# A change to a kernel

A Trainium2 kernel in raw Bass. Each change is traced through the code before it is run; then its result is given, and at the end why.

## The inputs

From the reference program:

~~~python
D_MODEL = 1024
BATCH = 1
SEQ = 512
DEPTH = 1
PLE_DIM = 256
MIX_WIDTH = D_MODEL
ATTN_WIDTH = MIX_WIDTH // 2
SGU_WIDTH = MIX_WIDTH - ATTN_WIDTH
HEAD_DIM = 64
N_ATTN_HEADS = ATTN_WIDTH // HEAD_DIM
N_SGU_GROUPS = 4
SGU_GROUP_DIM = SGU_WIDTH // N_SGU_GROUPS
SGU_CHUNK = 128
DILATION_PAIRS = ((128, 1), (512, 4), (2048, 16))
QBLK = 128
D_FF = ((8 * D_MODEL + 3 * 256 - 1) // (3 * 256)) * 256
PROJ_COLS = 3 * ATTN_WIDTH + 2 * SGU_WIDTH
EPS = 1e-6
NEG = -1e30
DEPTH_2 = 2
N_MIXERS = 2
N_A_LAYERS = (DEPTH_2 + 1) // 2
N_B_LAYERS = DEPTH_2 // 2
Q_BLOCK = 128
SB_HEADS = 16
SB_HEAD_DIM = D_MODEL // SB_HEADS
DSA_HEADS = 16
DSA_LATENT = 128
DSA_V_DIM = D_MODEL // DSA_HEADS
IDX_HEADS = 8
IDX_DIM = 64
TOPK_MAX = 256
DSA_IN = DSA_HEADS * DSA_LATENT + DSA_LATENT + IDX_HEADS * IDX_DIM + IDX_DIM + IDX_HEADS
NUM_BUCKETS = 32
MAX_DISTANCE = 128
FFN_DIM = 2816
CONV_W = 3
RMS_EPS = 1e-6
NEG_2 = -1e30
_drawn_inputs = setup_inputs
def setup_inputs(seed=0):
    out = dict(first_inputs(seed))
    for name, value in second_inputs(seed + 1).items():
        if name != "x":
            out[name + "_2"] = value
    return out
def setup_inputs(seed=0):
    import zlib
    import numpy as np
    out = dict(_drawn_inputs(seed))
    spreads = {}
    factors = {'sgu_ln_g': 3.478,
     'sgu_ln_b': 6.822,
     'b_pe_gate': 8.0,
     'ada_b_2': 6.372,
     'norm_mix_2': 6.356,
     'norm_ffn_2': 4.896,
     'dsa_q_norm_2': 8.0,
     'dsa_k_norm_2': 8.0,
     'rel_bias_2': 5.067,
     'ffn_conv_b_2': 8.0}
    for name, (base, spread) in spreads.items():
        noise = np.random.default_rng([zlib.crc32(name.encode()), seed]).standard_normal(out[name].shape)
        drawn = base * np.exp(spread * noise) if base else spread * noise
        out[name] = __import__('jax').numpy.asarray(drawn.astype(out[name].dtype))
    for name, factor in factors.items():
        out[name] = (out[name] * factor).astype(out[name].dtype)
    return out
~~~

## The kernel

This version passes the check below. Parts that the changes do not touch are left out, as marked.

~~~python
from contextlib import ExitStack
import math
import numpy as np
import concourse.bass as bass
from concourse import mybir
F32 = mybir.dt.float32
F32R = mybir.dt.float32r
BF16 = mybir.dt.bfloat16
U32 = mybir.dt.uint32
ACT = mybir.ActivationFunctionType
ALU = mybir.AluOpType
P = 128
S = 512
D = 1024
DC = D // P
TT = S // P
# ... lines 17 to 19 left out
FF = 2816
FC = FF // P
PLE = 256
B_HEADS, B_HD = 16, 64
D_HEADS, D_LAT, D_V = 16, 128, 64
IDX_HEADS, IDX_DIM = 8, 64
# ... lines 26 to 30 left out
BLOCK = D
RAW = 4
SPLIT = 4
X_PARTS = 4
MOD = 6 * DC
SPAN = 640
ADA_STEP = 8
ADA_TURN = 12
ADA_LAST = (range(68, 71), range(71, 75))
# ... lines 40 to 46 stand in the diff
    START[_name] = _n
    _n += _count
# ... lines 49 to 56 stand in the diff
    FREED[_name] = (_eng, dict(_t))
    _t[_eng] += _count
FREED["end"] = ("act", dict(_t))
SPLITS = [("pre_mix", 8), ("sgu", 4), ("attn", 4), ("pre_ffn", 8), ("down1", FC), ("p", 2), ("pe_gate", 8), ("mix0", 8),
          ("battn", 8), ("ffn0", 8), ("down2", FC), ("mix1", 8), ("dattn", 8), ("ffn1", 8), ("down3", FC)]
SPLIT_AT, _n = {}, 0
for _name, _count in SPLITS:
    SPLIT_AT[_name] = _n
# ... lines 65 to 80 left out
    before = 0
# ... lines 82 to 85 left out
X_AT = {"post_mix": 0, "post_ffn": 8, "pe_gate": 16, "out2": 24, "down2": 32, "out3": 40, "down3": 48}
# ... lines 87 to 96 left out
def two_blocks(nc, x_in, p_in, vecs_in, stream_in, ada_in, consts_in, bias_in, onehot_in, rel_in, wi_in,
               sgu_g_in, sgu_b_in, bs_in, ws_in, c_in, scratch, out):
    ctx = ExitStack()
    def sb(name, shape, dt=F32, stack=None):
        return (stack or ctx).enter_context(nc.sbuf_tensor(name, shape, dt))
    def sem(name):
        return ctx.enter_context(nc.semaphore(name))
    with ctx:
        x = sb("x", [P, DC, S])
        a_hi = sb("a_hi", [P, DC, S], F32R)
        a_lo = sb("a_lo", [P, DC, S], F32R)
        raw = sb("raw", [P, RAW, BLOCK])
        w_hi = sb("w_hi", [P, SPLIT, BLOCK], F32R)
# ... lines 110 to 117 stand in the diff
        vecs = sb("vecs", [P, N_VECS])
        consts = sb("consts", [P, len(CONSTS), P])
        ident_b = sb("ident_b", [P, P], BF16)
        strict_b = sb("strict_b", [P, P], BF16)
        neg_ones_r = sb("neg_ones_r", [P, P], F32R)
        neg_suffix_r = sb("neg_suffix_r", [P, P], F32R)
# ... lines 124 to 144 left out
        with ExitStack() as second:
            probs_t = sb("probs_t", [P, 4, S], F32, second)
            ctx.push(second.pop_all())
        with ExitStack() as first:
            cond = sb("cond", [P, D], F32, first)
        with ExitStack() as second:
            k_lat = sb("k_lat", [P, S], F32, second)
            not_selected = sb("not_selected", [P, TT, S], BF16, second)
# ... lines 153 to 159 stand in the diff
        neg_ones = consts[:, 2, :]
        neg_suffix = consts[:, 3, :]
        upper = consts[:, 4, :]
        causal = consts[:, 5, :]
        strict = consts[:, 6, :]
# ... lines 165 to 169 left out
        def f32(ap):
            return ap.bitcast(F32)
        raw_landed = [sem(f"raw_landed{j}") for j in range(RAW)]
        zeroed = sem("zeroed")
        split_begun = sem("split_begun")
        high_ready = sem("high_ready")
        split_ready = sem("split_ready")
        block_done = sem("block_done")
# ... lines 178 to 187 left out
        scaled_ready, hi_ready, lo_ready, lo_pool_ready = sem("scaled_ready"), sem("hi_ready"), sem("lo_ready"), sem("lo_pool_ready")
        x_ready = sem("x_ready")
# ... lines 190 to 205 left out
        def freed(name, n):
            eng, before = FREED[name]
            if eng == "x":
                return x_ready, X_AT[name] + n
            return banks_free[eng], 4 + before[eng] + n
        def low_done(name, c):
            if name not in POOL_LOWS:
                return lo_ready, LOW_AT[name] + c + 1
            return (lo_pool_ready, POOL_AT[name] + c // 2 + 1) if c % 2 else (lo_ready, LOW_AT[name] + c // 2 + 1)
        def pe_begin(pe, name):
            before = FREED[name][1]
            pe.wait_ge(banks_free["act"], 4 + before["act"])
            pe.wait_ge(banks_free["dve"], 4 + before["dve"])
        def pe_three_passes(pe, o, lhs_hi, lhs_lo, rhs_hi, rhs_lo, start, stop, **kw):
            pe.matmul(o, lhs_hi, rhs_hi, start=start, stop=False, **kw)
            pe.matmul(o, lhs_hi, rhs_lo, start=False, stop=False, **kw)
            return pe.matmul(o, lhs_lo, rhs_hi, start=False, stop=stop, **kw)
        def pe_tile(pe, name, j, i, first_bank=0, norm=None):
# ... lines 224 to 232 left out
            m.then_inc(block_done, 1)
        def pe_tile_pair(pe, name, j, chunks, high, low, start=True, stop=True):
            tiles = [(bank[j + n], (START[name] + j + n) % SPLIT) for n in range(2)]
            for n in range(2):
                pe.wait_ge(split_ready, START[name] + 1 + j + n)
                pe.wait_ge(*freed(name, j + n - 3))
            for k in chunks:
                cols = slice(k * P, (k + 1) * P)
                pe.wait_ge(*high(k))
                for o, s in tiles:
                    pe.matmul(o[:], w_hi[:, s, cols], a_hi[:, k, :], start=start and k == chunks[0], stop=False, skip_group_check=True)
                    pe.matmul(o[:], w_lo[:, s, cols], a_hi[:, k, :], start=False, stop=False, skip_group_check=True)
                pe.wait_ge(*low(k))
                for o, s in tiles:
                    last = stop and k == chunks[-1]
                    m = pe.matmul(o[:], w_hi[:, s, cols], a_lo[:, k, :], start=False, stop=last, skip_group_check=True)
                    if last:
                        m.then_inc(block_done, 1)
        def pe_tiles(pe, name, split=None, norm=None):
            n = COUNT[name]
            pe_begin(pe, name)
            done = 0
            if split == "attn":
                for j in (0, 2):
                    pe_tile_pair(pe, name, j, range(4, 8), lambda k: (hi_ready, SPLIT_AT["sgu"] + k - 3), lambda k: low_done("sgu", k - 4), stop=False)
                    if j == 0:
                        pe_spread(pe, "attn")
                for j in (0, 2):
# ... lines 261 to 267 stand in the diff
            if (n - done) // 4 > 1:
                with pe.Fori(done // 4, n // 4) as r:
                    for j in range(4):
                        pe_tile(pe, name, j, r * 4 + j)
# ... lines 272 to 278 stand in the diff
                    i = 4 * h + b
                    s = (START[name] + i) % SPLIT
                    pe.wait_ge(split_ready, START[name] + i + 1)
                    for t in range(TT):
                        if h and b == 0:
                            pe.wait_ge(*freed(name, t + 1))
                        for k2 in range(2):
# ... lines 286 to 293 stand in the diff
            return (bank[0] if name in ("post_ffn", "mix1") else bank[4])[:, 0:TT]
        def pe_sum_group(pe, name, g):
            size, before = NORM_GROUPS[name][g], sum(NORM_GROUPS[name][:g])
            if size > 1:
                pe.wait_ge(sq_added, ADDED_AT[name] + before + size - g - 1)
# ... lines 299 to 311 left out
        def pe_norm(pe, name, first=0):
# ... lines 313 to 315 left out
        def pe_down(pe, name, n, norm=None):
            def chunk(j, i, start=False):
                hi, lo = (first_hi, first_lo) if start else (a_hi[:, j, :], a_lo[:, j, :])
                s = (START[name] + j) % SPLIT
                pe.wait_ge(split_ready, START[name] + 1 + i)
                pe.wait_ge(lo_ready, LOW_AT[name] + 1 + i)
                for c in (4, 5, 6, 7, 0, 1, 2, 3) if start else range(DC):
                    if start and c == 0:
                        pe_begin(pe, {"down1": "pe_proj", "down2": "qi", "down3": "end"}[name])
                    m = pe_three_passes(pe, bank[c][:], w_hi[:, s, c * P:(c + 1) * P], w_lo[:, s, c * P:(c + 1) * P],
                                        hi, lo, start, False, skip_group_check=True)
# ... lines 327 to 358 left out
        def pe_attention(pe, sems, units, queries, keys, values, probs, mask, evacuated, read="masked"):
            n = len(units)
            for step in range(n + 4):
                if step < n:
                    h, i = units[step]
                    cols = P * (i + 1)
# ... lines 365 to 392 left out
        def dve_attention(v, sems, units, tables, base, low=None, scaled=False):
            for step in range(len(units) + 5):
                if low is not None and step >= 5 and units[step - 5][0] % 2 and units[step - 5][1] == TT - 1:
                    low(v, units[step - 5][0] // 2)
                if step < len(units):
                    u = step
                    h, i = units[u]
                    cols = P * (i + 1)
# ... lines 401 to 405 left out
                if 1 <= step <= len(units):
                    u = step - 1
                    h, i = units[u]
                    cols = P * (i + 1)
# ... lines 410 to 414 left out
        def act_attention(a, sems, units, probs, base, evacuate, scale=None):
            late = scale is not None
            for step in range(len(units) + 3 + late):
                if late and step < len(units):
                    u = step
                    h, i = units[u]
                    cols = P * (i + 1)
# ... lines 422 to 424 left out
                    a.activation(tmp[:, u % 4, 0:cols], bank[u % 3][:, 0:cols], ACT.Copy, scale=scale(h, i)).then_inc(sems["scaled"], 1)
                if late <= step < len(units) + late:
                    u = step - late
                    h, i = units[u]
                    cols = P * (i + 1)
                    a.wait_ge(sems["masked"], u + 1)
                    a.activation(tmp[:, u % 4, 0:cols], tmp[:, u % 4, 0:cols], ACT.Exp, bias=neg_max[:, base + u:base + u + 1],
                                 scale=-1.0, accum_out=den[:, base + u:base + u + 1]).then_inc(sems["exp"], 1)
                if 1 + late <= step <= len(units) + late:
                    u = step - 1 - late
                    h, i = units[u]
                    cols = P * (i + 1)
# ... lines 437 to 439 left out
                    a.activation(probs(u)[:, 0:cols], bank[(3, 5)[u % 2]][:, 0:cols], ACT.Copy).then_inc(sems["copied"], 1)
                if step >= 3 + late:
                    u = step - 3 - late
                    h, i = units[u]
                    if h % 2 and i == TT - 1:
                        a.wait_ge(sems["out"], u + 1)
# ... lines 446 to 556 stand in the diff
                act_square(a, name, c, src)
        def act_square(a, name, c, src):
            g, place, added = square_place(name, c)
            g += GROUP_AT[name]
# ... lines 561 to 574 left out
        def dve_inverse(v, steps, sums, width, rms_done, n):
            mean, r, a, b = (steps[:, k, :] for k in range(1, 5))
            v.tensor_scalar(mean, sums, 1.0 / width, EPS, ALU.mult, ALU.add).then_inc(inverse_step, 1)
# ... lines 578 to 584 left out
            v.scalar_tensor_tensor(mean, b, 1.5, r, ALU.add, ALU.mult).then_inc(inverse_step, 1)
            v.wait_ge(inverse_step, 5 * n + 5)
        def dve_diag(v, name, add=True, wait=True):
# ... lines 588 to 605 left out
        def write_low(e, sem_done, split, c, shift=None, first=0):
# ... lines 607 to 612 left out
        def dve_scale_split(v, name, split, chunks, srcs, gain, shift=None, first=0):
# ... lines 614 to 669 left out
        def _(sp):
            for j in range(X_PARTS):
                part = slice(j * DC // X_PARTS, (j + 1) * DC // X_PARTS)
# ... lines 673 to 689 left out
        def _(pool):
            def split(j, s, b, turn, wait=True):
                pool.wait_ge(raw_landed[j], turn * 16 + 16)
                if wait:
                    pool.wait_ge(block_done, b - (SPLIT - 1))
                pool.sem_inc(split_begun, 1)
                pool.tensor_scalar(w_hi[:, s, :], raw[:, j, :], 1.0, 1.0, ALU.mult, ALU.mult).then_inc(high_ready, 1)
                pool.wait_ge(high_ready, b + 1)
                pool.tensor_tensor(w_lo[:, s, :], raw[:, j, :], f32(w_hi[:, s, :]), ALU.subtract).then_inc(split_ready, 1)
# ... lines 699 to 701 left out
            def split_stream(first, end):
                turns = (end - first) // RAW
                with pool.Fori(0, turns) as r:
                    for j in range(first, first + RAW):
                        split(j % RAW, j % SPLIT, r * RAW + j, r + j // RAW)
                for b in range(first + turns * RAW, end):
                    split(b % RAW, b % SPLIT, b, b // RAW)
            pool.memset(big[64:P, 0:A_HEADS:2, :], 0.0).then_inc(zeroed, 1)
            pool.wait_ge(zeroed, 1)
            pool.memset(big[0:64, 1:A_HEADS:2, :], 0.0).then_inc(zeroed, 1)
            pool.wait_ge(zeroed, 2)
            for b in range(AHEAD):
                split(b, b, b, 0, wait=False)
            pool_lows("pre_mix")
            for b in range(AHEAD, SPLIT):
# ... lines 717 to 737 stand in the diff
            pool_lows("mix1")
            split_stream(START["qi"] + AHEAD, START["gu3"] + AHEAD)
            pool_lows("ffn1")
            split_stream(START["gu3"] + AHEAD, N_BLOCKS)
        @block.tensor
        def _(pe):
            pe.wait_ge(masks_ready, 4)
            pe_norm(pe, "pre_mix")
            pe.wait_ge(onehot_landed, 32)
            big_flat = big[:].rearrange("p c s -> p (c s)")
            for n in range(2):
# ... lines 749 to 755 stand in the diff
            pe.wait_ge(ws_masked, 1)
            for g in range(GROUPS):
                if g == 3:
                    pe.wait_ge(mixed_step, 1)
                for i in range(TT):
# ... lines 761 to 766 left out
            pe.wait_ge(*freed("v", 4))
            pe.wait_ge(mixed_step, 4)
            pe.wait_ge(zeroed, 2)
# ... lines 770 to 780 left out
            pe_tiles(pe, "gu1", "pre_ffn")
# ... lines 782 to 787 left out
            pe.wait_ge(*low_done("p", 1))
            for b in range(2):
                s = (START["pe_proj"] + b) % SPLIT
                pe.wait_ge(split_ready, START["pe_proj"] + b + 1)
                for t in range(4):
                    pe.wait_ge(*freed("pe_proj", 4 * b + t - 3))
                    for k in range(2):
                        o = (2 * t + k) * P
                        m = pe_three_passes(pe, bank[t][:], w_hi[:, s, o:o + P], w_lo[:, s, o:o + P],
                                            a_hi[:, 4 + k, :], a_lo[:, 4 + k, :], k == 0, k == 1)
                    m.then_inc(*((pe_ready, 1) if t < 3 else (block_done, 1)))
                    if b == 0 and t == 1:
# ... lines 800 to 810 stand in the diff
            pe_tiles(pe, "gu2", "ffn0")
            pe_down(pe, "down2", 1, norm="mix1")
            pe_norm(pe, "mix1", 3)
            pe_tiles(pe, "qi", "mix1")
            pe_tiles(pe, "ki")
# ... lines 816 to 821 left out
            def index_scores(n):
                i, h = 1 + n // IDX_HEADS, n % IDX_HEADS
                cols = P * (i + 1)
                if n == 0:
                    pe.wait_ge(*freed("ki", 1))
# ... lines 827 to 875 left out
        def act_tile(a, name, n, b, dst, func=ACT.Copy, **kw):
            a.wait_ge(block_done, b + 1)
            a.activation(dst, bank[n % 4][:], func, **kw).then_inc(banks_free["act"], 1)
        def act_query_pair(a, name, c, scale):
            a.wait_ge(block_done, START[name] + c + 1)
            for half in range(2):
                rows = slice(64 * half, 64 * half + 64)
                m = a.activation(big[rows, 2 * c + half, :], bank[c % 4][rows, :], ACT.Copy, scale=scale)
            m.then_inc(banks_free["act"], 1)
        def ada_load(a, n, m):
            a.dma_start(y_flat[:, m * D:(m + 1) * D], ada_in[bass.ds(n, 1)].rearrange("o p k -> (o p) k")).then_inc(ada_landed[m], 16)
        def act_conv(a, layer):
            phase = "gu2" if layer == 0 else "gu3"
            a.preload_act_table(ACT.Silu)
            def turn(r, split=False):
                for jj in range(2):
                    a.wait_ge(hidden_ready, layer * FC + jj + 1 + 2 * r)
                    for g in range(2):
# ... lines 894 to 896 left out
                        a.activation(tmp[:, n, :], bank[n][:], ACT.Identity, bias=vecs[:, bass.ds(r * 16 + (col + 3), 1)],
                                     scale=vecs[:, bass.ds(r * 16 + (col + 2), 1)]).then_inc(conv_base, 1)
# ... lines 899 to 918 left out
        def _(a):
# ... lines 920 to 990 left out
                        silu_tile(jj, START["gu1"] + 4 * turn + 2 * jj + 1 + 8 * r,
                                  [(r * ADA_TURN + (ADA_STEP + n), n % 4) for n in range(q, q + 3)])
            for jj in range(2):
                silu_tile(jj, START["gu1"] + 2 * (FC - 2 + jj) + 1, [(n, n % 4) for n in ADA_LAST[jj]])
# ... lines 995 to 998 left out
            for k in range(2):
                a.activation(a_hi[:, 4 + k, :], big[:, 22 + k, :], ACT.Copy).then_inc(hi_ready, 1)
# ... lines 1001 to 1003 left out
            for c in range(DC):
                if c % 4 < 3:
                    a.wait_ge(pe_ready, 3 * (c // 4) + c % 4 + 1)
                else:
                    a.wait_ge(block_done, START["pe_proj"] + c // 4 + 1)
                a.activation(big[:, c, :], bank[c % 4][:], ACT.Copy).then_inc(banks_free["act"], 1)
            for c in range(DC):
                a.wait_ge(x_ready, X_AT["post_ffn"] + c + 1)
                a.activation(a_hi[:, c, :], x[:, c, :], ACT.Copy).then_inc(hi_ready, 1)
            for c in range(DC):
                if c >= 4:
                    a.wait_ge(x_ready, X_AT["pe_gate"] + c - 3)
                act_tile(a, "pe_gate", c, START["pe_gate"] + c, tmp[:, c % 4, :], ACT.Sigmoid, bias=vec("b_pe_gate", c))
                if c:
                    act_x_square(a, "mix0", "pe_gate", c - 1)
            act_x_square(a, "mix0", "pe_gate", DC - 1)
# ... lines 1020 to 1038 stand in the diff
            act_x_squares(a, "ffn0", "out2")
            act_rms(a, "ffn0")
            act_high(a, "ffn0", DC, shift=lambda c: mod(0, 3, c))
            act_conv(a, 0)
            act_split_hidden(a, "down2")
# ... lines 1044 to 1047 left out
                act_tile(a, "qi", c, START["qi"] + c, big[:, 16 + c, :])
            a.wait_ge(block_done, START["ki"] + 1)
            a.activation(tmp[0:64, 2, :], bank[0][0:64, :], ACT.Copy)
            a.activation(tmp[64:P, 3, :], bank[0][64:P, :], ACT.Copy).then_inc(banks_free["act"], 1)
            a.wait_ge(wi_ready, 1)
            a.activation(wi[:].rearrange("p t h -> p (t h)"), bank[7][:, 0:TT * IDX_HEADS], ACT.Copy,
                         scale=IDX_HEADS ** -0.5).then_inc(wi_taken, 1)
            def head_square(m):
                b = START["lat"] if m == 0 else START["dq"] + m - 1
                a.wait_ge(block_done, b + 1)
                if m >= 2:
                    a.wait_ge(qsum_ready, m - 1)
                a.activation(tmp[:, m % 2, :], bank[m % 4][:], ACT.Square).then_inc(qsq_ready, 1)
                if m == 0:
                    a.activation(lat_hi[:], bank[0][:], ACT.Copy).then_inc(lat_split, 1)
                a.activation(k_lat[:] if m == 0 else big[:, m - 1, :], bank[m % 4][:], ACT.Copy).then_inc(banks_free["act"], 1)
            def index_relu(n):
                cols = P * (2 + n // IDX_HEADS)
# ... lines 1066 to 1090 left out
            act_attention(a, d_sems, d_units, lambda u: probs_t[:, u % 4, :], n_stat // 2, d_evacuate,
                          scale=lambda h, i: q_rms[:, 1, h * TT + i:h * TT + i + 1])
# ... lines 1093 to 1138 left out
        def dve_residual(v, update, layer, which, ready, n, norm=None):
# ... lines 1140 to 1151 left out
        def _(v):
# ... lines 1153 to 1234 left out
            for k in range(2):
                v.wait_ge(hi_ready, SPLIT_AT["p"] + k + 1)
                v.tensor_tensor(a_lo[:, 4 + k, :], big[:, 22 + k, :], f32(a_hi[:, 4 + k, :]), ALU.subtract).then_inc(lo_ready, 1)
            dve_diag(v, "post_ffn")
            dve_post_norm(v, "post_ffn", 1)
            for c in range(DC):
                v.wait_ge(hi_ready, SPLIT_AT["pe_gate"] + c + 1)
                v.tensor_tensor(a_lo[:, c, :], x[:, c, :], f32(a_hi[:, c, :]), ALU.subtract).then_inc(lo_ready, 1)
            v.wait_ge(ada_copied, 1 + FC // 4)
            v.wait_ge(ada_done, 2 * MOD)
            v.tensor_tensor(mods[:], mods[:], vec("ada_b_2", 0, 2 * MOD), ALU.add).then_inc(mods_ready, 1)
            v.wait_ge(mods_ready, 1)
            for n in range(4):
                layer, which = n // 2, (1, 4)[n % 2]
                name = ("norm_mix_2", "norm_ffn_2")[n % 2]
                at = layer * MOD + which * DC
                v.scalar_tensor_tensor(gains[:, n, :], mods[:, at:at + DC], 1.0, vec(name, layer * DC, DC), ALU.add,
                                       ALU.mult).then_inc(mods_ready, 1)
            for c in range(DC):
                v.wait_ge(*freed("pe_gate", c + 1))
                v.tensor_tensor(tmp[:, c % 4, :], tmp[:, c % 4, :], big[:, c, :], ALU.mult).then_inc(gate_step, 1)
                v.wait_ge(gate_step, c + 1)
                v.tensor_tensor(x[:, c, :], x[:, c, :], tmp[:, c % 4, :], ALU.add).then_inc(x_ready, 1)
                if c:
                    dve_add_square(v, "mix0", c - 1)
            dve_add_square(v, "mix0", DC - 1)
            dve_diag(v, "mix0", add=False)
# ... lines 1262 to 1270 stand in the diff
            dve_conv(v, 0)
            dve_split_hidden(v, "down2")
            dve_residual(v, "down2", 0, 5, lambda c: wait_down(v, 1, c), 8, "mix1")
            dve_diag(v, "mix1", add=False)
            dve_scale_split(v, "mix1", "mix1", DC, lambda c: x[:, c, :], lambda c: gains[:, 2, c:c + 1], lambda c: mod(1, 0, c))
# ... lines 1276 to 1278 left out
            v.tensor_tensor(wi_lo[:].rearrange("p k h -> p (k h)"), wi_raw[:], f32(wi_hi[:]).rearrange("p k h -> p (k h)"),
                            ALU.subtract).then_inc(wi_split, 1)
            v.wait_ge(*low_done("mix1", DC - 1))
            v.memset(tmp[64:P, 2, :], 0.0).then_inc(index_init, 1)
            v.memset(tmp[0:64, 3, :], 0.0).then_inc(index_init, 1)
# ... lines 1284 to 1288 left out
            def index_add(n):
                i, h = 1 + n // IDX_HEADS, n % IDX_HEADS
                cols = P * (i + 1)
# ... lines 1292 to 1297 left out
                v.scalar_tensor_tensor(big[:, 20 + i, 0:cols], probs_t[:, n % 4, 0:cols], wi[:, i, h:h + 1], big[:, 20 + i, 0:cols],
                                       ALU.mult, ALU.add).then_inc(index_added, 1)
            def top_round(n):
                i, turn = 1 + n // (TOPK // 8), n % (TOPK // 8)
                cols = P * (i + 1)
# ... lines 1303 to 1346 left out
    return np.stack([np.asarray(tiles[n], np.float32) for n in CONSTS], axis=1)
# ... lines 1348 to 1363 left out
def tile_blocks(w):
    k, n = w.shape
    return w.reshape(k // P, P, n // P, P).transpose(2, 1, 0, 3).reshape(n // P, P, k)
def token_blocks(w):
    k, n = w.shape
    return w.reshape(k // 256, 2, P, n // S, S).transpose(3, 0, 2, 1, 4).reshape(-1, P, BLOCK)
# ... lines 1370 to 1374 left out
def weight_stream(a):
    w_in, sb_in, dsa = a["w_in"][0], a["sb_w_in_2"][0], a["dsa_w_in_2"][0]
# ... lines 1377 to 1380 left out
    ki = dsa[:, o3:o4]
    parts = {
        "q": tile_blocks(w_in[:, 0:ATT]), "k": tile_blocks(w_in[:, ATT:2 * ATT]), "v": token_blocks(w_in[:, 2 * ATT:3 * ATT]),
        "u": tile_blocks(w_in[:, 3 * ATT:4 * ATT]), "z": token_blocks(w_in[:, 4 * ATT:5 * ATT]),
# ... lines 1385 to 1391 stand in the diff
        "dq": tile_blocks(dsa[:, 0:o1]), "uv": a["dsa_w_uv_2"][0].transpose(1, 0, 2).reshape(1, P, BLOCK),
        "out3": tile_blocks(a["dsa_w_out_2"][0]),
        "gu3": pair_blocks(a["ffn_w_up_2"][1]), "down3": a["ffn_w_down_2"][1].reshape(FC, P, D),
    }
    return np.concatenate([parts[name] for name, _ in PHASES], axis=0)
# ... lines 1397 to 1401 left out
    return np.concatenate(parts, axis=1)
# ... lines 1403 to 1435 left out
~~~

## The check

Each version is built for the chip and then run in the instruction-level simulator with its race detector on. The run must end, and the outputs must be finite and agree with the reference within bounds. A version can fail by a data race, a semaphore race, a deadlock, NaN or inf, wrong values, a read of memory that it has not written, or a refusal by the build. The simulator fills memory that was never written with NaN and refuses most reads of bytes that still belong to an earlier tile.

## Change 1, to the kernel above

~~~diff
--- before.py
+++ after.py
@@ -40,7 +40,7 @@
 AHEAD = 2
 PHASES = [("z", 4), ("u", 4), ("q", 4), ("k", 4), ("v", 4), ("out1", 8), ("gu1", 2 * FC), ("down1", FC),
           ("pe_proj", 2), ("pe_gate", 8),
-          ("bq", 8), ("bk", 8), ("bv", 8), ("out2", 8), ("gu2", 2 * FC), ("down2", FC),
+          ("bv", 8), ("bqk", 16), ("out2", 8), ("gu2", 2 * FC), ("down2", FC),
           ("qi", 4), ("ki", 1), ("lat", 1), ("dq", 16), ("uv", 1), ("out3", 8), ("gu3", 2 * FC), ("down3", FC)]
 START, _n = {}, 0
 for _name, _count in PHASES:
@@ -49,8 +49,8 @@
 N_BLOCKS = _n
 COUNT = dict(PHASES)
 TILES = [("z", "act", 4), ("u", "act", 4), ("q", "act", 4), ("k", "act", 4), ("v", "act", 4), ("out1", "act", 8),
-         ("gu1", "dve", 44), ("pe_proj", "act", 8), ("pe_gate", "act", 8), ("bq", "act", 8), ("bk", "act", 8),
-         ("bv", "act", 8), ("out2", "x", 8), ("gu2", "dve", 44), ("qi", "act", 4), ("ki", "act", 1),
+         ("gu1", "dve", 44), ("pe_proj", "act", 8), ("pe_gate", "act", 8), ("bv", "act", 8), ("bqk", "act", 16),
+         ("out2", "x", 8), ("gu2", "dve", 44), ("qi", "act", 4), ("ki", "act", 1),
          ("lat", "act", 1), ("dq", "act", 16), ("uv", "act", 8), ("out3", "x", 8), ("gu3", "dve", 44)]
 FREED, _t = {}, {"act": 0, "dve": 0, "x": 0}
 for _name, _eng, _count in TILES:
@@ -110,8 +110,14 @@
         w_lo = sb("w_lo", [P, SPLIT, BLOCK], F32R)
         big = sb("big", [P, 24, S])
         tmp = sb("tmp", [P, 4, S])
-        y = sb("y", [P, DC, S])
-        bias = sb("bias", [P, DC, S])
+        with ExitStack() as first:
+            y = sb("y", [P, DC, S], F32, first)
+            bias = sb("bias", [P, DC, S], F32, first)
+        with ExitStack() as second:
+            soft = sb("soft", [P, 6, S], F32, second)
+            sp_hi = sb("sp_hi", [P, 5, S], F32R, second)
+            sp_lo = sb("sp_lo", [P, 5, S], F32R, second)
+            ctx.push(second.pop_all())
         squares = sb("squares", [P, 2, S])
         square_sum = sb("square_sum", [P, 2, S])
         rms = sb("rms", [P, 5, TT])
@@ -153,7 +159,9 @@
             lat_hi = sb("lat_hi", [P, S], F32R, second)
             lat_lo = sb("lat_lo", [P, S], F32R, second)
             ctx.push(second.pop_all())
-        bank = [ctx.enter_context(nc.psum_tensor(f"bank{i}", [P, S], F32)) for i in range(8)]
+        bank = [ctx.enter_context(nc.psum_tensor(f"bank{i}", [P, S], F32)) for i in range(6)]
+        last_banks = ctx.enter_context(nc.psum_tensor("bank6", [P, 2, S], F32))
+        bank += [last_banks[:, i, :] for i in range(2)]
         rstd_bank = bank[5]
         ident = consts[:, 0, :]
         ones = consts[:, 1, :]
@@ -261,7 +269,8 @@
                     pe_tile_pair(pe, name, j, range(4), lambda k: (hi_ready, SPLIT_AT["attn"] + k + 1), lambda k: low_done("attn", k), start=False)
                 done = 4
             elif split is not None:
-                pe_tile_pair(pe, name, 0, range(DC), lambda k: (hi_ready, SPLIT_AT[split] + k + 1), lambda k: low_done(split, k))
+                pe_tile_pair(pe, name, 0, range(B_EARLY if split == "battn" else 0, DC), lambda k: (hi_ready, SPLIT_AT[split] + k + 1), lambda k: low_done(split, k),
+                             start=split != "battn")
                 for j in range(2, 4):
                     pe_tile(pe, name, j, j)
                 done = 4
@@ -272,7 +281,7 @@
                 done = n // 4 * 4
             for i in range(done, n):
                 pe_tile(pe, name, i % 4, i, norm=norm if i == n - 1 else None)
-        def pe_token_tiles(pe, name, halves=1):
+        def pe_token_tiles(pe, name, halves=1, split=None):
             pe_begin(pe, name)
             for h in range(halves):
                 for b in range(4):
@@ -286,8 +295,8 @@
                             k = 2 * b + k2
                             hi, lo = w_hi[:, s, k2 * S:(k2 + 1) * S], w_lo[:, s, k2 * S:(k2 + 1) * S]
                             xh, xl = a_hi[:, k, t * P:(t + 1) * P], a_lo[:, k, t * P:(t + 1) * P]
-                            if name == "z" and t == 0:
-                                pe.wait_ge(*low_done("pre_mix", k))
+                            if split and h == t == 0:
+                                pe.wait_ge(*low_done(split, k))
                             m = pe_three_passes(pe, bank[t][:], xh, xl, hi, lo, k == 0, k == DC - 1)
                     m.then_inc(block_done, 1)
         def sum_columns(name):
@@ -446,111 +455,177 @@
                         evacuate(a, h // 2)
         b_z, b_neg, b_exp, b_ln, b_sp, b_hi, b_lo, b_e, b_a, b_out, b_evac = (
             sem(f"b_{k}") for k in ("scores", "neg_abs", "exp", "ln", "softplus", "high", "low", "logits", "weights", "out", "evac"))
-        B_PLACE = [(0, 0), (1, 0), (2, 0), (1, 384)]
-        B_COLS = [S, S, 256]
-        B_ORDER = (1, 2, 0)
-        B_TILES = {1: (1, 3), 2: (2,), 0: (0,)}
         y_flat = y[:].rearrange("p c s -> p (c s)")
-        bias_flat = bias[:].rearrange("p c s -> p (c s)")
-        hi_flat = a_hi[:].rearrange("p c s -> p (c s)")
-        lo_flat = a_lo[:].rearrange("p c s -> p (c s)")
-        def b_bank(h, n):
-            return bank[(1, 5, 7)[h % 3] if n == 1 else ((0, 2), (3, 6))[h % 2][n // 2]]
-        def b_slice(flat, slots, h, n, cols=None, at=0):
-            o = (h % slots) * 1280 + n * S + at
-            return flat[:, o:o + (B_COLS[n] if cols is None else cols)]
-        def soft_buf(h, n):
-            return b_slice(y_flat, 3, h, n)
-        def sp_high(h, n, cols=None, at=0):
-            return b_slice(hi_flat, 2, h, n, cols, at)
-        def sp_low(h, n, cols=None, at=0):
-            return b_slice(lo_flat, 2, h, n, cols, at)
-        def weight_buf(h, n, cols=None, at=0):
-            return b_slice(bias_flat, 3, h, n, cols, at)
+        B_PAIRS, B_UNITS = B_HEADS // 2, 5
+        B_DENSE, B_WEIGHTS = (0, 1), 8
+        B_EARLY = 6
+        def b_out_bank(c):
+            return bank[1 if c < B_PAIRS - 1 else 2]
+        def b_place(side, j):
+            return ((3 + side, 0), (side, 0), (2, 256 * side), (side, 384))[j]
+        def b_bank(side, j):
+            return bank[(2 + side, 4 + side, 6 + side, 4 + side)[j]], (0, 0, 0, 384)[j]
+        def b_logits(u):
+            return last_banks[:, :, 0:256] if u == 2 else bank[(4, 5, None, 2, 3)[u]][:]
+        def b_unit(t, u):
+            return t[:, u, :].rearrange("p (n s) -> p n s", n=2) if u == 2 else t[:, u, :]
         def b_values(h, j):
-            return (tmp, probs_t)[h // 8][:, j, P * (h % 8 // 2):P * (h % 8 // 2) + P]
+            return (tmp, probs_t)[h // 8][:, j, 64 * (h % 8):64 * (h % 8) + 64]
+        def pe_dense(pe, name, i, b):
+            s = (START[name] + i) % SPLIT
+            pe.wait_ge(split_ready, START[name] + 1 + i)
+            pe.wait_ge(*freed(name, i - 1))
+            for k in range(DC):
+                m = pe_three_passes(pe, bank[b][:], w_hi[:, s, k * P:(k + 1) * P], w_lo[:, s, k * P:(k + 1) * P],
+                                    a_hi[:, k, :], a_lo[:, k, :], k == 0, k == DC - 1)
+            m.then_inc(block_done, 1)
         def pe_stick(pe):
-            for step in range(B_HEADS + 2):
-                if step < B_HEADS:
-                    h = step
-                    for n in B_ORDER:
-                        turns = 3 if n == 1 else 2
-                        if h >= turns:
-                            pe.wait_ge(b_a, 3 * (h - turns) + B_ORDER.index(n) + 1)
-                        for j in B_TILES[n]:
-                            at = B_PLACE[j][1]
-                            w = S - P * j
-                            pe.matmul(b_bank(h, n)[:, at:at + w], big[:, 16 + h // 2, j * P:(j + 1) * P],
-                                      big[:, h, j * P:S], start=j != 3, stop=True, skip_group_check=True)
-                            m = pe.matmul(b_bank(h, n)[:, at:at + P], ident_b[:], strict_b[:], start=False, stop=True,
-                                          skip_group_check=True)
-                        m.then_inc(b_z, 1)
-                if 1 <= step <= B_HEADS:
-                    h = step - 1
-                    for n in B_ORDER:
-                        pe.wait_ge(b_lo, 3 * h + (3 if n == 0 else 2))
-                        for j in B_TILES[n]:
-                            at = B_PLACE[j][1]
+            def logits(c, side, j, first):
+                o, at = b_bank(side, j)
+                rows = slice(64 * side, 64 * side + 64)
+                pe.matmul(o[:, at:at + S - P * j], big[rows, 16 + c, j * P:(j + 1) * P], big[rows, c, j * P:S],
+                          start=first, stop=True, skip_group_check=True)
+            def mask(side, j):
+                o, at = b_bank(side, j)
+                return pe.matmul(o[:, at:at + P], ident_b[:], strict_b[:], start=False, stop=True, skip_group_check=True)
+            def logits_of_later_keys(c):
+                pe.wait_ge(*freed("bqk", 2 * c + 2))
+                if c:
+                    pe.wait_ge(b_a, B_UNITS * (c - 1) + 3)
+                for j in (1, 3, 2):
+                    for side in range(2):
+                        logits(c, side, j, j != 3)
+                for side in range(2):
+                    mask(side, 1)
+                    mask(side, 3).then_inc(b_z, 1)
+                mask(0, 2)
+                mask(1, 2).then_inc(b_z, 1)
+            def logits_of_first_keys(c):
+                if c:
+                    pe.wait_ge(b_a, B_UNITS * c)
+                logits(c, 0, 0, True)
+                logits(c, 1, 0, True)
+                for side in range(2):
+                    mask(side, 0).then_inc(b_z, 1)
+            def suffixes(c):
+                for u in range(B_UNITS):
+                    pe.wait_ge(b_lo, B_UNITS * c + max(u + 1, 3))
+                    for side in range(2):
+                        for j in range(TT):
+                            if b_place(side, j)[0] != u:
+                                continue
+                            o, at = b_bank(side, j)
                             for j2 in range(j, TT):
-                                n2, at2 = B_PLACE[j2]
+                                u2, at2 = b_place(side, j2)
                                 w = S - P * j2
-                                for part in (sp_high, sp_low):
-                                    m = pe.matmul(b_bank(h, n)[:, at + P * (j2 - j):at + P * (j2 - j) + w],
-                                                  (neg_suffix_r if j2 == j else neg_ones_r)[:], part(h, n2, w, at2),
-                                                  start=False, stop=True, skip_group_check=True)
-                        m.then_inc(b_e, 1)
-                if step >= 2:
-                    h = step - 2
-                    pe.wait_ge(b_a, 3 * (h + 1))
-                    if h:
-                        pe.wait_ge(b_evac, h)
-                    o = bank[4]
-                    for j in range(TT):
-                        n, at = B_PLACE[j]
-                        w = S - P * j
-                        m = pe.matmul(o[:, P * j:S], b_values(h, j), weight_buf(h, n, w, at), start=j == 0, stop=j == TT - 1)
-                    m.then_inc(b_out, 1)
+                                first = at + P * (j2 - j)
+                                for part in (sp_hi, sp_lo):
+                                    m = pe.matmul(o[:, first:first + w], (neg_suffix_r if j2 == j else neg_ones_r)[:],
+                                                  part[:, u2, at2:at2 + w], start=False, stop=True, skip_group_check=True)
+                    m.then_inc(b_e, 1)
+            def outputs(c):
+                pe.wait_ge(b_a, B_UNITS * (c + 1))
+                pe.wait_ge(*freed("bqk", 2 * min(c + 2, B_PAIRS)))
+                for j in range(TT):
+                    for side in range(2):
+                        u, at = b_place(side, j)
+                        m = pe.matmul(b_out_bank(c)[64 * side:64 * side + 64, P * j:S], b_values(2 * c + side, j),
+                                      big[:, B_WEIGHTS + u, at:at + S - P * j], start=j == 0, stop=j == TT - 1)
+                m.then_inc(b_out, 1)
+            for n in range(2):
+                pe_dense(pe, "bqk", n, B_DENSE[n])
+            logits_of_later_keys(0)
+            logits_of_first_keys(0)
+            for c in range(B_PAIRS):
+                if c < B_PAIRS - 1:
+                    for n in range(2):
+                        if n and c:
+                            pe.wait_ge(b_evac, c)
+                        pe_dense(pe, "bqk", 2 * (c + 1) + n, B_DENSE[n])
+                else:
+                    pe_begin(pe, "out2")
+                    pe.wait_ge(*low_done("battn", B_EARLY))
+                    pe_tile_pair(pe, "out2", 0, range(B_EARLY), lambda k: (hi_ready, SPLIT_AT["battn"] + k + 1),
+                                 lambda k: low_done("battn", k), stop=False)
+                suffixes(c)
+                if c < B_PAIRS - 1:
+                    logits_of_later_keys(c + 1)
+                outputs(c)
+                if c < B_PAIRS - 1:
+                    logits_of_first_keys(c + 1)
         def dve_stick(v):
-            for h in range(B_HEADS):
-                for k, n in enumerate(B_ORDER):
-                    v.wait_ge(b_z, 3 * h + k + 1)
-                    if h >= 3 and k == 0:
-                        v.wait_ge(b_lo, 3 * (h - 2))
-                    v.tensor_scalar(soft_buf(h, n).bitcast(U32), b_bank(h, n)[:, 0:B_COLS[n]].bitcast(U32), 0x80000000, None,
-                                    ALU.bitwise_or).then_inc(b_neg, 1)
-                for k, n in enumerate(B_ORDER):
-                    v.wait_ge(b_ln, 3 * h + k + 1)
-                    v.scalar_tensor_tensor(soft_buf(h, n), b_bank(h, n)[:, 0:B_COLS[n]], 0.0, soft_buf(h, n),
-                                           ALU.max, ALU.add).then_inc(b_sp, 1)
-                    if h >= 2 and k == 0:
-                        v.wait_ge(b_e, 3 * (h - 1))
-                    v.wait_ge(b_sp, 3 * h + k + 1)
-                    v.tensor_copy(sp_high(h, n), soft_buf(h, n)).then_inc(b_hi, 1)
+            def negative(c, u):
+                v.wait_ge(b_z, B_UNITS * c + u + 1)
+                if c:
+                    v.wait_ge(b_lo, B_UNITS * (c - 1) + u + 1)
+                v.tensor_scalar(b_unit(soft, u).bitcast(U32), b_logits(u).bitcast(U32), 0x80000000, None,
+                                ALU.bitwise_or).then_inc(b_neg, 1)
+            def softplus(c, u):
+                v.wait_ge(b_ln, B_UNITS * c + u + 1)
+                v.scalar_tensor_tensor(b_unit(soft, u), b_logits(u), 0.0, b_unit(soft, u), ALU.max, ALU.add).then_inc(b_sp, 1)
+                if c and u == 0:
+                    v.wait_ge(b_e, B_UNITS * c)
+                v.wait_ge(b_sp, B_UNITS * c + u + 1)
+                v.tensor_copy(sp_hi[:, u, :], soft[:, u, :]).then_inc(b_hi, 1)
+            for c in range(B_PAIRS):
+                for u in range(3):
+                    negative(c, u)
+                softplus(c, 0)
+                for u in range(3, B_UNITS):
+                    negative(c, u)
+                if c == B_PAIRS - 1:
+                    dve_low_of_bank(v, "battn", c - 1, b_out_bank(c - 1))
+                for u in range(1, B_UNITS):
+                    softplus(c, u)
+                if c == B_PAIRS - 2:
+                    for k in range(B_EARLY):
+                        v.wait_ge(hi_ready, SPLIT_AT["battn"] + k + 1)
+                        v.tensor_tensor(a_lo[:, k, :], big[:, k, :], f32(a_hi[:, k, :]), ALU.subtract).then_inc(lo_ready, 1)
+            dve_low_of_bank(v, "battn", B_PAIRS - 1, b_out_bank(B_PAIRS - 1))
         def dve_low_of_bank(v, name, c, b):
             v.wait_ge(hi_ready, SPLIT_AT[name] + c + 1)
             v.tensor_tensor(a_lo[:, c, :], b[:], f32(a_hi[:, c, :]), ALU.subtract).then_inc(lo_ready, 1)
         def act_stick(a):
-            for step in range(B_HEADS + 2):
-                if step < B_HEADS:
-                    h = step
-                    for k, n in enumerate(B_ORDER):
-                        a.wait_ge(b_neg, 3 * h + k + 1)
-                        a.activation(soft_buf(h, n), soft_buf(h, n), ACT.Exp).then_inc(b_exp, 1)
-                    for k, n in enumerate(B_ORDER):
-                        a.wait_ge(b_exp, 3 * h + k + 1)
-                        a.activation(soft_buf(h, n), soft_buf(h, n), ACT.Ln, bias=1.0).then_inc(b_ln, 1)
-                if 1 <= step <= B_HEADS:
-                    h = step - 1
-                    for k, n in enumerate(B_ORDER):
-                        a.wait_ge(b_e, 3 * h + k + 1)
-                        if h >= 3 and k == 0:
-                            a.wait_ge(b_out, h - 2)
-                        a.activation(weight_buf(h, n), b_bank(h, n)[:, 0:B_COLS[n]], ACT.Exp).then_inc(b_a, 1)
-                if step >= 2:
-                    h = step - 2
-                    rows = slice(64 * (h % 2), 64 * (h % 2) + 64)
-                    a.wait_ge(b_out, h + 1)
-                    a.activation(big[rows, h - h % 2, :], bank[4][rows, :], ACT.Copy).then_inc(b_evac, 1)
+            def projection(i):
+                if i % 2:
+                    act_tile(a, "bqk", B_DENSE[1], START["bqk"] + i, big[:, 16 + i // 2, :])
+                else:
+                    act_tile(a, "bqk", B_DENSE[0], START["bqk"] + i, big[:, i // 2, :], scale=B_HD ** -0.5)
+            def evacuate(c):
+                a.wait_ge(b_out, c + 1)
+                if c < B_EARLY:
+                    a.activation(big[:, c, :], b_out_bank(c)[:], ACT.Copy).then_inc(b_evac, 1)
+                else:
+                    a.activation(a_hi[:, c, :], b_out_bank(c)[:], ACT.Copy).then_inc(hi_ready, 1)
+            def high_of_early(k):
+                a.wait_ge(block_done, START["bqk"] + 2 * B_PAIRS)
+                a.wait_ge(b_evac, k + 1)
+                a.activation(a_hi[:, k, :], big[:, k, :], ACT.Copy).then_inc(hi_ready, 1)
+            for i in range(2):
+                projection(i)
+            for c in range(B_PAIRS):
+                for u in range(B_UNITS + 1):
+                    if u < B_UNITS:
+                        a.wait_ge(b_neg, B_UNITS * c + u + 1)
+                        a.activation(soft[:, u, :], soft[:, u, :], ACT.Exp).then_inc(b_exp, 1)
+                    if u:
+                        a.wait_ge(b_exp, B_UNITS * c + u)
+                        a.activation(soft[:, u - 1, :], soft[:, u - 1, :], ACT.Ln, bias=1.0).then_inc(b_ln, 1)
+                    if c and u == 2:
+                        evacuate(c - 1)
+                if c < B_PAIRS - 1:
+                    for n in range(2):
+                        projection(2 * (c + 1) + n)
+                for u in range(B_UNITS):
+                    if c == B_PAIRS - 2:
+                        high_of_early(u)
+                    a.wait_ge(b_e, B_UNITS * c + u + 1)
+                    if c and u == 0:
+                        a.wait_ge(b_out, c)
+                    a.activation(b_unit(big[:, B_WEIGHTS:B_WEIGHTS + B_UNITS, :], u), b_logits(u), ACT.Exp).then_inc(b_a, 1)
+                if c == B_PAIRS - 2:
+                    high_of_early(B_EARLY - 1)
+            evacuate(B_PAIRS - 1)
         def act_squares(a, name, srcs, waits):
             for c, src in enumerate(srcs):
                 a.wait_ge(*waits(c))
@@ -717,21 +792,17 @@
                 split(b, b, b, 0, wait=False)
             split_stream(SPLIT, START["gu1"] + AHEAD)
             pool_lows("pre_ffn")
-            split_stream(START["gu1"] + AHEAD, START["bq"] + AHEAD)
-            pool.wait_ge(x_ready, X_AT["pe_gate"] + DC)
-            pool.wait_ge(split_ready, START["bq"] + AHEAD)
-            pool.memset(big[64:P, 0:B_HEADS:2, :], 0.0).then_inc(zeroed, 1)
-            pool.wait_ge(zeroed, 3)
-            pool.memset(big[0:64, 1:B_HEADS:2, :], 0.0).then_inc(zeroed, 1)
-            pool.wait_ge(zeroed, 4)
+            split_stream(START["gu1"] + AHEAD, START["bv"] + AHEAD)
             pool_lows("mix0")
-            split_stream(START["bq"] + AHEAD, START["out2"] + SPLIT)
-            for h in range(B_HEADS):
-                for n in (1, 2, 0):
-                    pool.wait_ge(b_hi, 3 * h + (1, 2, 0).index(n) + 1)
-                    if h >= 2 and n == 1:
-                        pool.wait_ge(b_e, 3 * (h - 1))
-                    pool.tensor_tensor(sp_low(h, n), soft_buf(h, n), f32(sp_high(h, n)), ALU.subtract).then_inc(b_lo, 1)
+            split_stream(START["bv"] + AHEAD, START["bqk"] + 4)
+            for c in range(B_PAIRS):
+                for u in range(B_UNITS):
+                    pool.wait_ge(b_hi, B_UNITS * c + u + 1)
+                    if c and u == 0:
+                        pool.wait_ge(b_e, B_UNITS * c)
+                    pool.tensor_tensor(sp_lo[:, u, :], soft[:, u, :], f32(sp_hi[:, u, :]), ALU.subtract).then_inc(b_lo, 1)
+                for b in range(START["bqk"] + 2 * c + 4, START["bqk"] + 2 * c + 6):
+                    split(b % RAW, b % SPLIT, b, b // RAW)
             split_stream(START["out2"] + SPLIT, START["gu2"] + AHEAD)
             pool_lows("ffn0")
             split_stream(START["gu2"] + AHEAD, START["qi"] + AHEAD)
@@ -749,7 +820,7 @@
                 m = pe.matmul(bank[6 + n][0:D_HEADS, 0:SPAN // 2], big_flat[0:BUCKETS, 20 * S + SPAN:20 * S + SPAN + D_HEADS],
                               big_flat[0:BUCKETS, 20 * S + n * (SPAN // 2):20 * S + (n + 1) * (SPAN // 2)], start=True, stop=True)
             m.then_inc(rel_row, 1)
-            pe_token_tiles(pe, "z")
+            pe_token_tiles(pe, "z", split="pre_mix")
             pe_tiles(pe, "u")
             pe_tiles(pe, "q")
             pe.wait_ge(z_normed, 2 * 16 + TT)
@@ -800,11 +871,8 @@
                         pe_spread(pe, "post_ffn")
             pe_tiles(pe, "pe_gate", "pe_gate")
             pe_norm(pe, "mix0")
-            pe_tiles(pe, "bq", "mix0")
-            pe_tiles(pe, "bk")
-            pe_token_tiles(pe, "bv", 2)
+            pe_token_tiles(pe, "bv", 2, "mix0")
             pe.wait_ge(*freed("bv", 8))
-            pe.wait_ge(zeroed, 4)
             pe_stick(pe)
             pe_tiles(pe, "out2", "battn", norm="ffn0")
             pe_norm(pe, "ffn0", 1)
@@ -1020,19 +1088,11 @@
             act_rms(a, "mix0")
             a.wait_ge(mods_ready, 1)
             act_high(a, "mix0", DC, shift=lambda c: mod(0, 0, c))
-            for c in range(8):
-                act_query_pair(a, "bq", c, B_HD ** -0.5)
-            for c in range(8):
-                act_tile(a, "bk", c, START["bk"] + c, big[:, 16 + c, :])
             for h in range(2):
                 for t in range(TT):
                     act_tile(a, "bv", t, START["bv"] + 4 * h + 3, (tmp, probs_t)[h][:, t, :])
             act_stick(a)
-            a.wait_ge(b_e, 3 * B_HEADS)
-            for c in range(DC):
-                a.wait_ge(b_evac, 2 * c + 2)
-                a.activation(a_hi[:, c, :], big[:, 2 * c, :], ACT.Copy).then_inc(hi_ready, 1)
-            a.wait_ge(b_out, B_HEADS)
+            a.wait_ge(b_e, B_UNITS * B_PAIRS)
             for n, dst in enumerate((y, bias)):
                 src = bass.AP(tensor=scratch.tensor, offset=8 * n * SPAN, ap=[[1, P], [SPAN, 8], [1, S]])
                 a.dma_start(dst[:], src).then_inc(tables_landed, 16)
@@ -1262,9 +1322,6 @@
             v.wait_ge(mods_ready, 5)
             dve_scale_split(v, "mix0", "mix0", DC, lambda c: x[:, c, :], lambda c: gains[:, 0, c:c + 1], lambda c: mod(0, 0, c))
             dve_stick(v)
-            for c in range(DC):
-                v.wait_ge(hi_ready, SPLIT_AT["battn"] + c + 1)
-                v.tensor_tensor(a_lo[:, c, :], big[:, 2 * c, :], f32(a_hi[:, c, :]), ALU.subtract).then_inc(lo_ready, 1)
             dve_residual(v, "out2", 0, 2, lambda c: v.wait_ge(block_done, START["out2"] + c + 1), 4, "ffn0")
             dve_diag(v, "ffn0", add=False)
             dve_scale_split(v, "ffn0", "ffn0", DC, lambda c: x[:, c, :], lambda c: gains[:, 1, c:c + 1], lambda c: mod(0, 3, c))
@@ -1385,7 +1442,7 @@
         "out1": tile_blocks(a["w_out"][0]), "gu1": pair_blocks(a["w_gate_up"][0]), "down1": a["w_down"][0].reshape(FC, P, D),
         "pe_proj": a["w_pe_proj"][0].reshape(2, P, 2, 4, P).transpose(2, 1, 3, 0, 4).reshape(2, P, BLOCK),
         "pe_gate": tile_blocks(a["w_pe_gate"][0]),
-        "bq": tile_blocks(sb_in[:, 0:D]), "bk": tile_blocks(sb_in[:, D:2 * D]), "bv": token_blocks(sb_in[:, 2 * D:3 * D]),
+        "bqk": np.stack([tile_blocks(sb_in[:, 0:D]), tile_blocks(sb_in[:, D:2 * D])], axis=1).reshape(-1, P, BLOCK), "bv": token_blocks(sb_in[:, 2 * D:3 * D]),
         "out2": tile_blocks(a["sb_w_out_2"][0]),
         "gu2": pair_blocks(a["ffn_w_up_2"][0]), "down2": a["ffn_w_down_2"][0].reshape(FC, P, D),
         "qi": tile_blocks(dsa[:, o2:o3]), "ki": tile_blocks(np.concatenate([ki, ki], axis=1)), "lat": tile_blocks(dsa[:, o1:o2]),
~~~

### Trace

1. Hunks in order.
 - PHASES/TILES: bq, bk, bv become bv (8), bqk (16).
 - SBUF: `y`/`bias` now share bytes with `soft`, `sp_hi`, `sp_lo`.
 - PSUM: banks 6 and 7 become one tensor `last_banks`, and `bank[6]`, `bank[7]` become slices of it.
 - `pe_tiles`: the battn pair starts at chunk 6 with `start=False`. `pe_token_tiles` gets `split`.
 - Stick: head pairs with five units, for PE, DVE and ACT. Early highs and lows go into `a_hi`/`a_lo`.
 - Pool: half-zero memsets removed; lows interleaved with weight splits.
 - PE main: bv first, `zeroed` wait dropped. ACT/DVE main: old tails removed. Host: q and k blocks interleaved.

2. Space. `y`+`bias` = 2·16384 = 32768 B. `soft` 6·2048 = 12288, `sp_hi` and `sp_lo` 5·2048 = 10240 each, together 32768 B. There is no growth. PSUM is 6·2 KiB + 4 KiB = 16 KiB, the full eight banks. The stack form matches `cond` with `k_lat`.

3. Block numbers. START: z 0, out1 20, gu1 28, down1 72, pe_proj 94, pe_gate 96, bv 104, bqk 112, out2 128. The host emits `np.stack([q,k],axis=1).reshape(-1,P,BLOCK)`, giving q0,k0,q1,k1. PE takes `2*(c+1)+n`, and ACT writes even i to `big[:, i//2]` with scale and odd i to `big[:, 16+i//2]`. These agree.

4. Does bv read finished highs and lows? `if split and h == t == 0: pe.wait_ge(*low_done(split, k))` runs for k=0..7 over b=0..3, before t=1..3 reuse the same k. A low follows its high. tmp is overwritten by ACT at bv; its last reads are those of the mix0 lows, on DVE and Pool, and PE waits for these before the `block_done` that ACT waits for. Closed.

5. Weight ring. Pool's stream ends at block 115. Pair c then splits 116+2c and 117+2c, waiting on block_done 113+2c and 114+2c.
 - c=0: 113 and 114 come from dense 0 and 1, before the loop.
 - c=3: blocks 122, 123 need 119, 120, which are dense 6, 7 from PE trip 2.
 - c=7: blocks 130, 131 need 127, 128.
 PE trip c needs up to block 112+2c+3, split on Pool trip c-1. At c=6 that is 127, from Pool c=5. At c=7 out2 needs 128 and 129, from c=6. The stream resumes at `START["out2"] + SPLIT` = 132, which waits 129, reached when the first out2 tile finishes. Nothing stalls.

6. Logits layout. u0 = side 0, j 1 and 3, bank 4; u1 the same in bank 5; u2 = j 2 in banks 6 and 7; u3, u4 = j 0 in banks 2 and 3. `b_z` gains 2+1+2 = 5 per pair in u order. In bank 4 the j=1 matmul has start True over columns 0:384, and j=3 has start False over 384:512. The Trainium skill's PSUM page says the start clears the bits of the whole bank, so j=3 overwrites there and the masks add. Rows 64:128 for side 1 replace the zero padding, and both operands start at that partition. The two row tiles go to different banks, so the row-tile bank hazard is not met between sides.

7. Suffix operands. For u=0, j=1 reads units 0, 2, 0; u=1 reads 1, 2, 1; u=2 reads 2 and 0/1; u=3 and 4 add their own. `max(u + 1, 3)` covers each. It also covers DVE's softplus read of the bank being accumulated: banks 6/7 need 3, bank 2 needs 4, bank 3 needs 5. `at2` is 256·side with w=256 for j2=2 and 384 with w=128 for j2=3, inside each unit.

8. Reuse of soft, sp and weights. `negative` waits `b_lo` 5(c-1)+u+1, after the copy and Pool's read. `sp_hi` waits `b_e` 5c on DVE and `sp_lo` the same on Pool. Same-engine steps are held by `b_exp` and `b_sp`. ACT's weights in big[8..12] wait `b_out` c. All five logit banks are freed through `b_a`: +3 for banks 4–7, 5c for 2 and 3.

9. Is bank 1, shared by dense and output, safe? Dense 2c+3 waits `b_evac` c for c≥1; the largest is 6, and `evacuate` increments it exactly for 0..5. `outputs(c)` waits `freed("bqk", 2*min(c+2,8))`, so tile 2c+3 has been evacuated. At c=6 the count is 16. Bank 0 is held by `freed(name, i-1)`. Both close.

10. Cycle check for a middle trip c=3. PE dense 9 waits b_evac 3, from ACT trip 3 at u=2. That needs b_neg 18 (later-key logits issued on PE trip 2) and b_out 3 (outputs(2) on trip 2). DVE negative(3,3) needs first-key logits, also from trip 2. ACT's projections 8 and 9 come after the Ln of unit 4 and need only dense 8 and 9. Then b_e needs lows from DVE and Pool, neither waiting on ACT's later work. No cycle.

11. Early highs. `high_of_early` waits block_done 128, so all dense reads of `a_hi`/`a_lo` are over. ACT trip 6 does k=0..4 between weights and 5 at the end; b_evac 6 came at u=2. DVE trip 6 waits for these after its last softplus, so b_e 35 can still be reached. Trip 7: `evacuate(6)` gives high 7, DVE takes low 6 from bank 1 after negative(7,4), whose logits were issued on PE trip 6. PE waits `low_done("battn", 6)` before overwriting bank 1. Counts end at 6+1+1 = 8 for both. `POOL_LOWS` is left out, but the old battn lows were all on DVE with `lo_ready`.

12. Split out2. Chunks 0..5 start banks 0 and 1 with stop False and no increment; suffixes(7) use banks 2–7 and outputs(7) bank 2, after `b_a` 40. Chunks 6 and 7 add with `start=False`. pe_tile j=2 reuses bank 2 only after low 7 was waited on. Weight slots 0 and 1 stay until block_done 129/130. Closed.

13. Output matmuls: M=64 at partitions 0 and 64 of one bank. Column tiles may share a bank, and the start bit clears only the written quadrants, so side 1's start leaves side 0 intact. Values: `h//8` chooses tmp or probs_t, columns 64·(h%8), matching the two bv halves.

14. Operands. ACT and DVE read `last_banks[:, :, 0:256]` across two banks; the skill's advanced page allows a multi-bank read on trn2. Softplus has one PSUM input. Pool touches only SBUF. The y/bias DMAs wait b_e 40, which covers soft (via b_lo) and both sp buffers. The dropped `b_out` wait guarded bias as weights, now in `big`. `zeroed` 3 and 4 have no remaining printed waiter.

15. Forecast. No printed line leaves a fault. The riskiest access is out2's early write to bank 1, closed by `pe.wait_ge(*low_done("battn", B_EARLY))`. The residue is builder behaviour over bank slices and unseen lines. A pass is expected.

Verdict before the run: it passes the check (chance of passing: 85 in 100).

### Result

The version passed the check.

## Why change 1 passed

A near version failed with a data race:

~~~text
PsumBankConflict: PSUM bank conflict (core 0): PE WRITE(bank2) and the earlier Activation READ(bank2) both use PSUM bank 2, partitions 0-31, and nothing orders them: the earlier instruction is Activation instruction #414 and engine PE is only synchronized with Activation instructions through #408.
Prior Instruction I-8115 : ACT Activation wait:S[b_out]>=1 out=[dt.float32@big_set:[[12288, 128], [1, 512]]] in=[dt.float32@bank2_set:[[512, 128], [1, 512]], 0, 1, 0] func=ActivationFunctionType.Copy  update:S[b_evac]++1
[cut]
~~~

From that version to this one (the hunks that bear on the fault; 2 others are left out):

~~~diff
--- before.py
+++ after.py
@@ -458,12 +458,14 @@
         y_flat = y[:].rearrange("p c s -> p (c s)")
         B_PAIRS, B_UNITS = B_HEADS // 2, 5
-        B_DENSE, B_OUT, B_WEIGHTS = (0, 2), 2, 8
+        B_DENSE, B_WEIGHTS = (0, 1), 8
         B_EARLY = 6
+        def b_out_bank(c):
+            return bank[1 if c < B_PAIRS - 1 else 2]
         def b_place(side, j):
             return ((3 + side, 0), (side, 0), (2, 256 * side), (side, 384))[j]
         def b_bank(side, j):
-            return bank[(1 + 2 * side, 4 + side, 6 + side, 4 + side)[j]], (0, 0, 0, 384)[j]
+            return bank[(2 + side, 4 + side, 6 + side, 4 + side)[j]], (0, 0, 0, 384)[j]
         def b_logits(u):
-            return last_banks[:, :, 0:256] if u == 2 else bank[(4, 5, None, 1, 3)[u]][:]
+            return last_banks[:, :, 0:256] if u == 2 else bank[(4, 5, None, 2, 3)[u]][:]
         def b_unit(t, u):
             return t[:, u, :].rearrange("p (n s) -> p n s", n=2) if u == 2 else t[:, u, :]
@@ -524,12 +526,9 @@
             def outputs(c):
                 pe.wait_ge(b_a, B_UNITS * (c + 1))
-                if c == B_PAIRS - 1:
-                    pe.wait_ge(*low_done("battn", c - 1))
-                elif c:
-                    pe.wait_ge(b_evac, c)
+                pe.wait_ge(*freed("bqk", 2 * min(c + 2, B_PAIRS)))
                 for j in range(TT):
                     for side in range(2):
                         u, at = b_place(side, j)
-                        m = pe.matmul(bank[B_OUT][64 * side:64 * side + 64, P * j:S], b_values(2 * c + side, j),
+                        m = pe.matmul(b_out_bank(c)[64 * side:64 * side + 64, P * j:S], b_values(2 * c + side, j),
                                       big[:, B_WEIGHTS + u, at:at + S - P * j], start=j == 0, stop=j == TT - 1)
                 m.then_inc(b_out, 1)
@@ -541,7 +540,10 @@
                 if c < B_PAIRS - 1:
                     for n in range(2):
+                        if n and c:
+                            pe.wait_ge(b_evac, c)
                         pe_dense(pe, "bqk", 2 * (c + 1) + n, B_DENSE[n])
                 else:
                     pe_begin(pe, "out2")
+                    pe.wait_ge(*low_done("battn", B_EARLY))
                     pe_tile_pair(pe, "out2", 0, range(B_EARLY), lambda k: (hi_ready, SPLIT_AT["battn"] + k + 1),
                                  lambda k: low_done("battn", k), stop=False)
@@ -593,7 +595,7 @@
                 a.wait_ge(b_out, c + 1)
                 if c < B_EARLY:
-                    a.activation(big[:, c, :], bank[B_OUT][:], ACT.Copy).then_inc(b_evac, 1)
+                    a.activation(big[:, c, :], b_out_bank(c)[:], ACT.Copy).then_inc(b_evac, 1)
                 else:
-                    a.activation(a_hi[:, c, :], bank[B_OUT][:], ACT.Copy).then_inc(hi_ready, 1)
+                    a.activation(a_hi[:, c, :], b_out_bank(c)[:], ACT.Copy).then_inc(hi_ready, 1)
             def high_of_early(k):
                 a.wait_ge(block_done, START["bqk"] + 2 * B_PAIRS)
~~~

The most fragile place is the bank shared by the second projection and the head outputs. `outputs(c)` writes bank 1 through `b_out_bank`, ACT empties it in `evacuate(c)` on its next trip, and the next dense of that bank starts with `start` true.

The near version had `B_DENSE` (0, 2) and `B_OUT` 2, and dense 5 (trip 1, n = 1) waited only for `freed(name, i - 1)`, which reaches projection 3. `evacuate(0)` comes later on ACT. After the last weight Exp of trip 0, which raises `b_a` to 5, ACT issues Exp, Exp, Ln, Exp, Ln, then the evacuation. That is six instructions after that Exp, which fits #408 as the Exp and #414 as the evacuation. The message prints `b_out` >= 1 and a read of bank 2. It does not name the PE instruction; dense 5 is likely.

Here `if n and c: pe.wait_ge(b_evac, c)` makes dense 5 wait for `b_evac` 1. In the other direction, `freed("bqk", 2 * min(c + 2, B_PAIRS))` in `outputs(c)` holds its write until projection 2c + 3 has been read. At the end, `low_done("battn", B_EARLY)` covers DVE's read of bank 1 before out2 writes there.

The rule is the PSUM page's: engines must be kept apart per bank and quadrant. The message reports the same conflict.

The trace in hindsight. Step 9 decided it: dense 2c + 3 waits `b_evac` c, at most 6, and `evacuate` increments six times; the recount agrees. Steps 10 to 12 close the cycle and the end case, with numbers that hold.

Step 8 is false in "All five logit banks": the five units use six banks, 2 to 7. Its `b_a` waits cover all six.

Step 4's order of highs and lows rests on left-out lines, and so does step 11's remark on `POOL_LOWS`. The pass settles both for the simulator, and also that the build accepts the two-bank read and the bank slices of step 14. Behaviour on a chip is not run.

To carry over. When a PSUM bank alternates between a projection and an output that another engine evacuates, check for each reuse that the writer waits on that evacuation's own semaphore, or on one from which that evacuation's completion follows. A wait on the evacuation of earlier projections does not cover it.
